# A change to a kernel

A Trainium2 kernel in Tile. Each change is traced through the code before it is run; then its result is given, and at the end why.

## The reference

~~~python
import jax, jax.numpy as jnp
from jax import lax
import numpy as np
D_MODEL = 1024
BATCH = 1
SEQ = 4096
DEPTH = 1
DEC_BATCH = 1
DEC_SEQ = 64
PAST_LEN = 1024
CHUNK = 64
SUB = 16
N_SUB = CHUNK // SUB
GLA_HEADS = 4
GLA_V = D_MODEL // 2
GLA_K = GLA_V // 2
GLA_DK = GLA_K // GLA_HEADS
GLA_DV = GLA_V // GLA_HEADS
GATE_RANK = 16
GATE_TAU = 16.0
HGRN_HEADS = 4
HGRN_W = D_MODEL - GLA_V
HGRN_D = HGRN_W // HGRN_HEADS
D_MIX = GLA_V + HGRN_W
IN_SPLITS = (GLA_K, GLA_K, GLA_V, GLA_V, GATE_RANK, HGRN_W, HGRN_W, HGRN_W, HGRN_W)
IN_COLS = sum(IN_SPLITS)
EPS = 1e-6
kernel_name = 'hymba_gla_hgrn2_stream_step'
def rms_norm(x, g):
    xf = x.astype(jnp.float32)
    y = xf * lax.rsqrt(jnp.mean(xf * xf, axis=-1, keepdims=True) + EPS)
    return (y * g.astype(jnp.float32)).astype(x.dtype)
def chunked_gla(q, k, v, g, s0):
    B, T, H, K = q.shape
    V = v.shape[-1]
    out_dtype = v.dtype
    pad = (-T) % CHUNK
    n = (T + pad) // CHUNK
    def to_chunks(a):
        a = jnp.pad(a.astype(jnp.float32), ((0, 0), (0, pad), (0, 0), (0, 0)))
        return a.reshape(B, n, CHUNK, H, a.shape[-1]).transpose(1, 0, 3, 2, 4)
    pos = jnp.arange(CHUNK)
    off_mask = pos[None, None, :] < (jnp.arange(N_SUB) * SUB)[:, None, None]
    diag_mask = jnp.tril(jnp.ones((SUB, SUB), dtype=bool))[:, :, None]
    def step(S, inp):
        qc, kc, vc, gc = inp
        b = jnp.cumsum(gc, axis=2)
        o_inter = jnp.einsum('bhck,bhkv->bhcv', qc * jnp.exp(b), S)
        qs = qc.reshape(B, H, N_SUB, SUB, K)
        ks = kc.reshape(B, H, N_SUB, SUB, K)
        vs = vc.reshape(B, H, N_SUB, SUB, V)
        bs = b.reshape(B, H, N_SUB, SUB, K)
        r = bs[:, :, :, 0] - gc.reshape(B, H, N_SUB, SUB, K)[:, :, :, 0]
        q_off = qs * jnp.exp(bs - r[:, :, :, None])
        k_off = kc[:, :, None] * jnp.exp(jnp.minimum(r[:, :, :, None] - b[:, :, None], 0.0))
        a_off = jnp.where(off_mask, jnp.einsum('bhnlk,bhnsk->bhnls', q_off, k_off), 0.0)
        diff = bs[:, :, :, :, None] - bs[:, :, :, None]
        decay = jnp.exp(jnp.where(diag_mask, diff, -jnp.inf))
        a_diag = jnp.einsum('bhntsk,bhnsk->bhnts', qs[:, :, :, :, None] * decay, ks)
        o_intra = (jnp.einsum('bhnls,bhsv->bhnlv', a_off, vc)
                   + jnp.einsum('bhnts,bhnsv->bhntv', a_diag, vs))
        b_last = b[:, :, -1]
        S_new = (S * jnp.exp(b_last)[..., None]
                 + jnp.einsum('bhck,bhcv->bhkv', kc * jnp.exp(b_last[:, :, None] - b), vc))
        return S_new, o_inter + o_intra.reshape(B, H, CHUNK, V)
    S, o = lax.scan(step, s0.astype(jnp.float32),
                    (to_chunks(q), to_chunks(k), to_chunks(v), to_chunks(g)))
    o = o.transpose(1, 0, 3, 2, 4).reshape(B, n * CHUNK, H, V)[:, :T]
    return o.astype(out_dtype), S
def mixer_layer(x, c, s_gla, s_hgrn, w_ada, b_ada, g_pre, w_in, w_alpha, b_alpha,
                g_on_gla, lb, g_on_hgrn, w_out, g_post):
    B, T, _ = x.shape
    mod = jnp.einsum('bd,de->be', c, w_ada) + b_ada
    shift, scale, gate = jnp.split(mod, 3, axis=-1)
    h = rms_norm(x, g_pre) * (1 + scale[:, None]) + shift[:, None]
    p = jnp.einsum('btd,de->bte', h, w_in)
    q_a, k_a, v_a, z_a, a_lr, q_h, f_h, i_h, z_h = jnp.split(
        p, np.cumsum(IN_SPLITS)[:-1].tolist(), axis=-1)
    log_alpha = jax.nn.log_sigmoid(
        (jnp.einsum('btr,rk->btk', a_lr, w_alpha) + b_alpha).astype(jnp.float32)) / GATE_TAU
    o_a, s_a = chunked_gla(
        q_a.reshape(B, T, GLA_HEADS, GLA_DK) * GLA_DK ** -0.5,
        k_a.reshape(B, T, GLA_HEADS, GLA_DK),
        v_a.reshape(B, T, GLA_HEADS, GLA_DV),
        log_alpha.reshape(B, T, GLA_HEADS, GLA_DK), s_gla)
    f = lb + (1.0 - lb) * jax.nn.sigmoid(f_h.astype(jnp.float32))
    o_h, s_h = chunked_gla(
        jax.nn.silu(q_h).reshape(B, T, HGRN_HEADS, HGRN_D),
        (1.0 - f).reshape(B, T, HGRN_HEADS, HGRN_D),
        i_h.reshape(B, T, HGRN_HEADS, HGRN_D),
        jnp.log(f).reshape(B, T, HGRN_HEADS, HGRN_D), s_hgrn)
    o_a = rms_norm(o_a, g_on_gla).reshape(B, T, GLA_V) * jax.nn.silu(z_a)
    o_h = rms_norm(o_h, g_on_hgrn).reshape(B, T, HGRN_W) * jax.nn.silu(z_h)
    o = jnp.einsum('bte,ed->btd', jnp.concatenate([o_a, o_h], axis=-1), w_out)
    y = x + gate[:, None] * rms_norm(o, g_post)
    return y, s_a, s_h
def setup_inputs(seed: int = 0) -> dict:
    key = jax.random.key(seed)
    ks = jax.random.split(key, 20)
    nrm = jax.random.normal
    f32 = jnp.float32
    return {
        'x_prompt': nrm(ks[0], (BATCH, SEQ, D_MODEL), f32),
        'x_sample': nrm(ks[1], (DEC_BATCH, DEC_SEQ, D_MODEL), f32),
        'c_prompt': nrm(ks[2], (BATCH, D_MODEL), f32),
        'c_sample': nrm(ks[3], (DEC_BATCH, D_MODEL), f32),
        'state_gla': 0.3 * nrm(ks[4], (DEPTH, DEC_BATCH, GLA_HEADS, GLA_DK, GLA_DV), f32),
        'state_hgrn': 0.3 * nrm(ks[5], (DEPTH, DEC_BATCH, HGRN_HEADS, HGRN_D, HGRN_D), f32),
        'w_ada': 0.5 * D_MODEL ** -0.5 * nrm(ks[6], (DEPTH, D_MODEL, 3 * D_MODEL), f32),
        'b_ada': 0.02 * nrm(ks[7], (DEPTH, 3 * D_MODEL), f32),
        'g_pre': 1.0 + 0.05 * nrm(ks[8], (DEPTH, D_MODEL), f32),
        'w_in': D_MODEL ** -0.5 * nrm(ks[9], (DEPTH, D_MODEL, IN_COLS), f32),
        'w_alpha': GATE_RANK ** -0.5 * nrm(ks[10], (DEPTH, GATE_RANK, GLA_K), f32),
        'b_alpha': 0.1 * nrm(ks[11], (DEPTH, GLA_K), f32),
        'g_onorm_gla': 1.0 + 0.05 * nrm(ks[12], (DEPTH, GLA_DV), f32),
        'hgrn_lb_logits': 0.3 * nrm(ks[13], (DEPTH + 1, HGRN_W), f32),
        'g_onorm_hgrn': 1.0 + 0.05 * nrm(ks[14], (DEPTH, HGRN_D), f32),
        'w_out': D_MIX ** -0.5 * nrm(ks[15], (DEPTH, D_MIX, D_MODEL), f32),
        'g_post': 1.0 + 0.05 * nrm(ks[16], (DEPTH, D_MODEL), f32),
    }
def reference(x_prompt, x_sample, c_prompt, c_sample, state_gla, state_hgrn, w_ada, b_ada, g_pre,
              w_in, w_alpha, b_alpha, g_onorm_gla, hgrn_lb_logits, g_onorm_hgrn, w_out, g_post):
    lower_bounds = jnp.cumsum(jax.nn.softmax(hgrn_lb_logits.astype(jnp.float32), axis=0), axis=0)
    bp = x_prompt.shape[0]
    zero_gla = jnp.zeros((bp, GLA_HEADS, GLA_DK, GLA_DV), jnp.float32)
    zero_hgrn = jnp.zeros((bp, HGRN_HEADS, HGRN_D, HGRN_D), jnp.float32)
    yp, ys = x_prompt, x_sample
    gla_p, hgrn_p, gla_s, hgrn_s = [], [], [], []
    for l in range(DEPTH):
        wl = (w_ada[l], b_ada[l], g_pre[l], w_in[l], w_alpha[l], b_alpha[l], g_onorm_gla[l],
              lower_bounds[l], g_onorm_hgrn[l], w_out[l], g_post[l])
        yp, sa, sh = mixer_layer(yp, c_prompt, zero_gla, zero_hgrn, *wl)
        gla_p.append(sa)
        hgrn_p.append(sh)
        ys, sa, sh = mixer_layer(ys, c_sample, state_gla[l], state_hgrn[l], *wl)
        gla_s.append(sa)
        hgrn_s.append(sh)
    new_gla_prompt = jnp.stack(gla_p).astype(x_prompt.dtype)
    new_hgrn_prompt = jnp.stack(hgrn_p).astype(x_prompt.dtype)
    new_gla_sample = jnp.stack(gla_s).astype(state_gla.dtype)
    new_hgrn_sample = jnp.stack(hgrn_s).astype(state_hgrn.dtype)
    return (yp, ys, new_gla_prompt, new_hgrn_prompt, new_gla_sample, new_hgrn_sample)
_drawn_inputs = setup_inputs
def setup_inputs(seed=0):
    import zlib
    import numpy as np
    out = dict(_drawn_inputs(seed))
    spreads = {}
    factors = {'state_gla': 2.837, 'state_hgrn': 6.958, 'g_onorm_gla': 3.762, 'g_onorm_hgrn': 3.771}
    for name, (base, spread) in spreads.items():
        noise = np.random.default_rng([zlib.crc32(name.encode()), seed]).standard_normal(out[name].shape)
        drawn = base * np.exp(spread * noise) if base else spread * noise
        out[name] = __import__('jax').numpy.asarray(drawn.astype(out[name].dtype))
    for name, factor in factors.items():
        out[name] = (out[name] * factor).astype(out[name].dtype)
    return out
~~~

## The kernel

This version passes the check below. Parts that the changes do not touch are left out, as marked.

~~~python
from contextlib import ExitStack
import concourse.bass as bass
import concourse.tile as tile
from concourse import mybir
F32 = mybir.dt.float32
F32R = mybir.dt.float32r
I32 = mybir.dt.int32
U8 = mybir.dt.uint8
AF = mybir.ActivationFunctionType
ALU = mybir.AluOpType
PSUM = bass.MemoryType.PSUM
DRAM = bass.MemoryType.DRAM
P = 128
D = 1024
KT = D // P
GROUP = 256
EPS = 1e-6
TAU = 16.0
C_QA, C_VA, C_ZA, C_AL, C_QH, C_FH, C_IH, C_ZH = 0, 512, 1024, 1536, 1552, 2064, 2576, 3088
NLOW = 5
class Kernel:
    def __init__(self, ctx, tc, t):
        self.ctx, self.tc, self.nc, self.t = ctx, tc, tc.nc, t
        self.seq = t["x_prompt"].shape[1]
        self.dec = t["x_sample"].shape[1]
        n = self.seq // GROUP
        self.groups = []
        for g in range(n):
            tl = [("p", g * GROUP + j * P, P, j * P) for j in range(GROUP // P)]
            if g == n - 1:
                tl.append(("s", 0, self.dec, GROUP))
            self.groups.append(tl)
        self.ng = n
    def pool(self, ctx, name, bufs=1, space=None):
        kw = {} if space is None else {"space": space}
        return ctx.enter_context(self.tc.tile_pool(name=name, bufs=bufs, **kw))
    BANKS = {"pj": 3, "tp": 1, "at": 2, "o": 1, "ms": 1}
    def ps(self, tag):
        return self.pp.tile([P, 512], F32, name=f"ps_{tag}", bufs=self.BANKS[tag])
    def tokens(self, g):
        return sum(r for _, _, r, _ in self.groups[g])
    def rstd(self, ms, n):
        nc = self.nc
        r, w = ms.shape[0], ms.shape[1]
        yt = self.small.tile([P, 4], F32, name="nwt_y")
        ut = self.small.tile([P, 4], F32, name="nwt_u")
        y, u = yt[:r, :w], ut[:r, :w]
        yi = yt.bitcast(I32)[:r, :w]
        nc.vector.tensor_scalar(ms, ms, 1.0 / n, EPS, ALU.mult, ALU.add)
        nc.vector.tensor_scalar(yi, ms.bitcast(I32), 1, None, ALU.logical_shift_right)
        nc.vector.tensor_scalar(yi, yi, -1.0, float(0x5F3759DF), ALU.mult, ALU.add)
        for _ in range(3):
            nc.vector.scalar_tensor_tensor(u, y, -0.5, y, ALU.mult, ALU.mult)
            nc.vector.tensor_tensor(u, u, ms, ALU.mult)
            nc.vector.scalar_tensor_tensor(y, u, 1.5, y, ALU.add, ALU.mult)
        return y
    def split(self, hi, lo, src):
        self.nc.scalar.copy(hi, src)
        self.nc.vector.tensor_tensor(lo, src, hi.bitcast(F32), ALU.subtract)
    def load_w(self, kt, pieces, tag="wu", stage=None):
        nc = self.nc
        w = sum(n for _, n in pieces)
        st = stage() if stage else self.wstage.tile([P, 528], F32, name="wst")
        o = 0
        for c, n in pieces:
            nc.sync.dma_start(st[:, o : o + n], self.t["w_in"][0, kt * P : (kt + 1) * P, c : c + n])
            o += n
        u = self.wunit(tag)
        self.split(u[:, :w], u[:, w : 2 * w], st[:, :w])
        return u[:, : 2 * w].rearrange("p (two c) -> p two c", two=2)
    def wunit(self, tag):
        return self.wpool.tile([P, 1056 if tag == "wv" else 1024], F32R, name=tag, bufs=8 if tag == "wv" else 16)
    def setup(self):
        nc, t, ctx = self.nc, self.t, self.ctx
        c = self.pool(ctx, "const")
        self.small = self.pool(ctx, "small", 4)
# ... lines 77 to 84 left out
        for g, tl in enumerate(self.groups):
            self.h_d.append(dram.tile([P, KT, self.tokens(g)], F32, name=f"h_d{g}"))
            self.oa_d.append([dram.tile([r, 512], F32, name=f"oa_d{g}_{j}") for j, (_, _, r, _) in enumerate(tl)])
            self.oh_d.append([dram.tile([r, 512], F32, name=f"oh_d{g}_{j}") for j, (_, _, r, _) in enumerate(tl)])
        self.gate_d = dram.tile([2, D], F32, name="gate_d")
        self.gate_p = dram.tile([8, 512], F32, name="gate_p")
        nc.scalar.preload_act_table_set("natural_log_exp_and_others")
        self.ident = c.tile([P, P], F32, name="ident")
        self.col = col = c.tile([P, 52], F32, name="col")
        self.c4 = c.tile([P, KT, 4], F32R, name="c4")
        self.gs = c.tile([P, KT, 2], F32, name="gs")
        self.sh = c.tile([P, KT, 2], F32, name="sh")
        self.mask = c.tile([P, NLOW, 64], U8, name="mask")
        self.dmask = c.tile([P, 2, 64], F32, name="dmask")
        self.balpha = col[:, 40:42]
        self.lb = c.tile([P, 4], F32, name="lb")
        self.oml = c.tile([P, 4], F32, name="oml")
        self.wal = c.tile([80, 256], F32R, name="wal")
        self.ats = [c.tile([P, 80], F32R, name=f"at{i}") for i in range(3)]
        with ExitStack() as s:
            one = self.pool(s, "setup")
            ap = self.pool(s, "ada", 3)
            rows = one.tile([52, P], F32, name="rows")
            v = lambda a: a.rearrange("(k p) -> k p", p=P)
            nc.sync.dma_start(rows[0:8], v(t["c_prompt"][0]))
            nc.sync.dma_start(rows[8:16], v(t["c_sample"][0]))
            nc.sync.dma_start(self.ident, t["ident"])
            pr = self.ps("tp")
            nc.tensor.transpose(pr[:, :16], rows[:16], self.ident[:16, :16])
            nc.vector.tensor_copy(col[:, :16], pr[:, :16])
            cT = col[:, 0:16].rearrange("p (s k) -> p k s", s=2)
            self.split(self.c4[:, :, 0:2], self.c4[:, :, 2:4], cT)
# ... lines 117 to 126 left out
            make = lambda n: ap.tile([P, D], F32R, name=n, bufs=3)
            for i, e in enumerate((1, 0)):
                pas = self.ada(lambda: ap.tile([P, D], F32, name="ada_st", bufs=4), make, e * D)
                am = ap.tile([4, D], F32, name="am", bufs=1)
# ... lines 131 to 135 left out
                m4 = ap.tile([P, KT, 4], F32, name="m4", bufs=1)
# ... lines 137 to 145 left out
    def setup_late(self):
# ... lines 147 to 153 left out
        nc.scalar.activation(e0, e0, AF.Exp)
        nc.vector.tensor_tensor(mx, e0[:, 0:4], e0[:, 4:8], ALU.add)
        nc.vector.reciprocal(mx, mx)
        nc.vector.tensor_tensor(self.lb, e0[:, 0:4], mx, ALU.mult)
        nc.vector.tensor_scalar(self.oml, self.lb, -1.0, 1.0, ALU.mult, ALU.add)
        war = self.etile()[:80, :256]
        nc.gpsimd.memset(war, 0.0)
        for i in range(3):
            nc.sync.dma_start(war[32 * i : 32 * i + 16], t["w_alpha"][0])
        wa = self.wal
        nc.vector.tensor_copy(wa, war)
        nc.vector.tensor_tensor(wa[32:64], war[32:64], wa[32:64].bitcast(F32), ALU.subtract)
        for a in self.ats:
            nc.gpsimd.memset(a.bitcast(F32), 0.0)
        m32 = self.etile().bitcast(I32)[:, : NLOW * 64].rearrange("p (l j) -> p l j", l=NLOW)
        nc.sync.dma_start(m32, t["mask"])
        nc.gpsimd.tensor_copy(self.mask, m32)
        nc.sync.dma_start(self.dmask, t["dmask"])
    def ada(self, stage, make, c0):
        nc = self.nc
        pas = [self.ps("pj") for _ in range(2)]
        for kt in range(KT):
            st = stage()
            nc.sync.dma_start(st, self.t["w_ada"][0, kt * P : (kt + 1) * P, c0 : c0 + D])
            hi, lo = make("ogh"), make("ogl")
            self.split(hi, lo, st)
            for i, u in enumerate((hi, lo)):
                for n in range(2):
                    nc.tensor.matmul(
                        pas[n][:4], self.c4[:, kt, :], u[:, n * 512 : n * 512 + 512],
                        start=kt == 0 and i == 0, stop=kt == KT - 1 and i == 1,
                    )
        return pas
    def gate_rows(self):
        nc, t = self.nc, self.t
        sts = [self.xp.tile([P, D], F32, name="xt", bufs=2) for _ in range(2)]
        slots = [st[:, i * 512 : i * 512 + 512] for st in sts for i in range(2)]
        LOAD, SPLIT = 3, 4
# ... lines 192 to 229 left out
    def x_begin(self, g):
        self.xs = {}
        for j in range(2):
            self.x_norm(g, j)
    def x_norm(self, g, j):
        nc, t = self.nc, self.t
        kind, r0, r, _ = self.groups[g][j]
        xt = self.xp.tile([P, D], F32, name="xt", bufs=2)
        junk = self.etile() if j == 2 else self.hp.tile([P, 2, GROUP], F32, name="hf", bufs=4).rearrange("p k c -> p (k c)")
        junk = junk.bitcast(mybir.dt.bfloat16)
        ss = self.small.tile([P, 1], F32, name="x_ss")
        src = t["x_prompt"] if kind == "p" else t["x_sample"]
# ... lines 242 to 246 left out
    def x_turn(self, g):
        nc = self.nc
        tl = self.groups[g]
        T = self.tokens(g)
        self.hf = hf = [self.hp.tile([P, 2, T], F32, name="hf", bufs=4) for _ in range(4)]
# ... lines 252 to 277 left out
    def load_hf(self, g):
        self.hf = [self.hp.tile([P, 2, self.tokens(g)], F32, name="hf", bufs=4) for _ in range(4)]
        for i in range(4):
            self.nc.sync.dma_start(self.hf[i], self.h_d[g][:, 2 * i : 2 * i + 2, :])
    def split_h(self):
        out = []
        T = self.hf[0].shape[2]
        for i in range(4):
            hi = self.hp.tile([P, 2, T], F32R, name="hh", bufs=5)
            lo = self.hp.tile([P, 2, T], F32R, name="hl", bufs=5)
            self.split(hi, lo, self.hf[i])
            out.append((hi, lo))
        return lambda k: (out[k // 2][0][:, k % 2, :], out[k // 2][1][:, k % 2, :])
    def proj_feat(self, ps, W, c0, h, T):
        n = 3 * KT
        i = 0
        for kt in range(KT):
            hi, lo = h(kt)
            wh, wl = W[kt][:, 0, c0 : c0 + P], W[kt][:, 1, c0 : c0 + P]
            for a, b in ((wh, hi), (wh, lo), (wl, hi)):
                self.nc.tensor.matmul(ps[:, :T], a, b, start=i == 0, stop=i == n - 1)
                i += 1
    def proj_tok(self, ps, W, c0, c1, h, o, r):
        n = 3 * KT
        i = 0
        for kt in range(KT):
            hi, lo = h(kt)
            hi, lo = hi[:, o : o + r], lo[:, o : o + r]
            wh, wl = W[kt][:, 0, c0:c1], W[kt][:, 1, c0:c1]
            for a, b in ((hi, wh), (hi, wl), (lo, wh)):
                self.nc.tensor.matmul(ps[:r, : c1 - c0], a, b, start=i == 0, stop=i == n - 1)
                i += 1
            if kt == 3:
                yield
    def attend(self, X, Q, K, F, rest, vs, S, CL, C, G, NS, done):
        nc, ap = self.nc, self.ap
        hf = CL // 2
        VG = C * G
        NH = VG * NS
        L = CL.bit_length() - 1
        Fv = F.rearrange("p g (j two) -> p g two j", two=2)
        Fe, Fo = Fv[:, :, 0, :], Fv[:, :, 1, :]
        def over_s(a):
            return a.unsqueeze(1).to_broadcast([P, NS, *a.shape[1:]])
        nc.vector.tensor_tensor(X[:, :, :, 2, :hf], X[:, :, :, 1, :hf], over_s(Fo), ALU.mult)
        if rest is None:
            A = ap.tile([P, C * 4, CL], F32, name="A", bufs=1)[:CL]
            T_tile = lambda l, n: ap.tile([P, VG, n], F32, name=f"T{l}", tag=f"T{2 - l % 2}", bufs=1)
        else:
            A = rest[:CL, : 4 * CL].rearrange("p (h t) -> p h t", t=CL)
            o_T = lambda n: 4 * CL + VG * (CL - 2 * n)
            T_tile = lambda l, n: rest[:, o_T(n) : o_T(n) + VG * n].rearrange("p (g b) -> p g b", b=n)
        for pr in range(NH // 2):
            pa = self.ps("at")[:CL, : 6 * hf].rearrange("p (h q j) -> p h q j", h=2, q=3)
            if NS == 2:
                nc.tensor.matmul(pa, K[:, pr, :], X[:, :, pr, :, :hf], start=True, stop=True)
            else:
                for i in range(2):
                    nc.tensor.matmul(
                        pa[:, i], K[:, 2 * pr + i, :], X[:, 0, 2 * pr + i, :, :hf], start=True, stop=True
                    )
            Av = A[:, 2 * pr : 2 * pr + 2, :].rearrange("p h (j two) -> p h two j", two=2)
            for i in range(2):
                nc.vector.tensor_tensor(Av[:, i], pa[:, i, 0:2, :], self.dmask[:CL, :, :hf], ALU.mult)
            nc.vector.copy_predicated(
                Av[:, :, 1, :], self.mask[:CL, 0, :hf].unsqueeze(1).to_broadcast([CL, 2, hf]), pa[:, :, 2, :]
            )
            if pr % 2 == 1:
                yield
        Ke = K.rearrange("p g (j two) -> p g two j", two=2)[:, :, 0, :]
        nc.vector.tensor_tensor(Ke, Ke, Fo, ALU.mult)
        Qv = Q[:, :, :, :CL].rearrange("p s g (j two) -> p s g two j", two=2)
        nc.vector.tensor_tensor(Qv[:, :, :, 1, :], X[:, :, :, 2, :hf], over_s(Fe), ALU.mult)
        nc.vector.tensor_tensor(Qv[:, :, :, 0, :], X[:, :, :, 0, :hf], over_s(Fe), ALU.mult)
        T = T_tile(1, hf)
        nc.vector.tensor_tensor(T, Fe, Fo, ALU.mult)
        yield
        for l in range(1, L):
            m = 1 << l
            nb = CL // (2 * m)
            Q2 = Q[:, :, :, :CL].rearrange("p s g (b two m) -> p s g b two m", two=2, m=m)[:, :, :, :, 1, :]
            K1 = K.rearrange("p g (b two m) -> p g b two m", two=2, m=m)[:, :, :, 0, :]
            pa = self.ps("at")[:CL, : NH * hf].rearrange("p (h j) -> p h j", h=NH)
            if m < 32:
                for g in range(VG):
                    nc.tensor.matmul(
                        pa[:, g * NS : (g + 1) * NS, :].rearrange("p s (b m) -> p s b m", m=m),
                        K[:, g, :], Q2[:, :, g], start=True, stop=True,
                    )
            else:
                for b in range(nb):
                    s0 = 2 * m * b
                    for g in range(VG):
# ... lines 371 to 373 left out
                        )
            Tv = T.rearrange("p g (b two) -> p g two b", two=2)
            Tf, Ts = Tv[:, :, 0, :], Tv[:, :, 1, :]
            Tfb = Tf.unsqueeze(3).to_broadcast([P, VG, nb, m])
            nc.vector.tensor_tensor(K1, K1, Ts.unsqueeze(3).to_broadcast([P, VG, nb, m]), ALU.mult)
            if NS == 1:
                nc.vector.tensor_tensor(Q2[:, 0], Q2[:, 0], Tfb, ALU.mult)
            else:
                for s in range(NS):
                    q = Q2[64 * s : 64 * s + 64, s]
                    nc.vector.tensor_tensor(q, q, Tfb[64 * s : 64 * s + 64], ALU.mult)
            Tn = T_tile(l + 1, nb)
            nc.vector.tensor_tensor(Tn, Tf, Ts, ALU.mult)
            T = Tn
            if m < 32:
                nc.vector.copy_predicated(
                    A.rearrange("p h (b two m) -> p h b two m", two=2, m=m)[:, :, :, 1, :],
                    self.mask[:CL, l, :hf].rearrange("p (b m) -> p b m", m=m).unsqueeze(1)
                    .to_broadcast([CL, NH, nb, m]),
                    pa.rearrange("p h (b m) -> p h b m", m=m),
                )
            else:
                for b in range(nb):
                    s0 = 2 * m * b
                    nc.scalar.copy(
                        A[s0 : s0 + m, :, s0 + m : s0 + 2 * m], pa[s0 : s0 + m, :, b * m : (b + 1) * m]
                    )
            yield
        w = P // NS
        for c in range(C):
            St = S[0]
            pk = self.ps("tp")[:CL, : G * P].rearrange("p (g k) -> p g k", g=G)
            for g in range(G):
                nc.tensor.transpose(pk[:, g, :], K[:, c * G + g, :], self.ident)
            kT = ap.tile([P, G, P], F32, name="kT", bufs=1)
# ... lines 409 to 418 left out
            junk = ap.tile([P, P], mybir.dt.bfloat16, name="sq", bufs=1)[:CL]
            ss = self.small.tile([P, 4], F32, name="o_ss")[:CL]
# ... lines 421 to 431 left out
            Sn = ap.tile([P, G, P], F32, name="S", bufs=2)
            if St is None:
                nc.vector.tensor_copy(Sn, pd)
            else:
                for g in range(G):
                    nc.vector.scalar_tensor_tensor(
                        Sn[:, g, :], St[:, g, :], T[:, c * G + g, 0:1], pd[:, g, :], ALU.mult, ALU.add
                    )
            S[0] = Sn
# ... lines 441 to 443 left out
    @staticmethod
    def state_ap(a, G, NS):
        return a[0, 0].rearrange("(g s) k v -> (s k) g v", s=NS)
    def open_recurrence(self, ctx):
        nc = self.nc
        self.ap = self.pool(ctx, "rec")
        self.Xg = self.ap.tile([P, 8, 3, 64], F32, name="Xg")
        self.Qg = self.ap.tile([P, 8, P], F32, name="Qg")
        for a in (self.Xg, self.Qg):
            nc.gpsimd.memset(a[0:64, 4:], 0.0)
            nc.gpsimd.memset(a[64:128, :4], 0.0)
    def rec_tiles(self, tl, G, NS):
        nc = self.nc
        out = []
        for C, CL in ((2, P), (1, self.dec))[: len(tl) - 1]:
            n = C * G * NS
            if C == 2:
                X, Q, A = self.Xg, self.Qg, None
                K = self.ap.tile([P, C, G, CL], F32, name=f"K{G}", tag="K", bufs=2)
                F = self.ap.tile([P, C, G, CL], F32, name=f"F{G}", tag="F", bufs=1)
            else:
                a, b = [self.xp.tile([P, D], F32, name="xt", bufs=2) for _ in range(2)]
                X = a[:, :384].rearrange("p (n q j) -> p n q j", q=3, j=32)
                Q = a[:, 384:640].rearrange("p (n t) -> p n t", t=64)
                K = a[:, 640 : 640 + G * CL].rearrange("p (c g t) -> p c g t", c=C, g=G)
                F = b[:, : G * CL].rearrange("p (c g t) -> p c g t", c=C, g=G)
                A = b[:, 256:]
                if NS == 2:
                    nc.gpsimd.memset(a[:, :640], 0.0)
            Xv = X[:, :n].rearrange("p (s c g) q j -> p s c g q j", s=NS, c=C)
            Qv = Q[:, :n].rearrange("p (s g) t -> p s g t", s=NS)
            out.append((C, CL, Xv, Qv, K, F, A))
        return out
    def proj_gla(self, g, h):
        nc = self.nc
        tl = self.groups[g]
        T = self.tokens(g)
        W = self.W1
        sets = self.rec_tiles(tl, 2, 2)
        o_of = (0, GROUP)
        for b in range(2):
            pq = self.ps("pj")
            self.proj_feat(pq, W["qk"], b * P, h, T)
            for (C, CL, X, _, _, _, _), o in zip(sets, o_of):
                for s in range(2):
                    rr = slice(64 * s, 64 * s + 64)
                    nc.scalar.activation(
                        X[rr, s, :, b, 0:2, :],
                        pq[rr, o : o + C * CL].rearrange("p (c j two) -> p c two j", c=C, two=2),
                        AF.Copy, scale=0.125,
                    )
            yield
        for b in range(2):
            pk = self.ps("pj")
            self.proj_feat(pk, W["qk"], 256 + b * P, h, T)
            for (C, CL, _, _, K, _, _), o in zip(sets, o_of):
# ... lines 500 to 502 left out
        def z_part(j, c0, c1, n):
            _, _, r, o = tl[j]
            pz = self.ps("pj")
            for _ in self.proj_tok(pz, W["z"], c0, c1, h, o, r):
                pass
            if c0 > 0:
                es.append(self.etile()[:r])
            e = es[j][:, c0 : c0 + n]
            nc.scalar.activation(e, pz[:r, :n], AF.Exp, scale=-1.0)
# ... lines 512 to 515 left out
        aT = self.ap.tile([80, T], F32R, name="aT", bufs=1)
        for j, (_, _, r, o) in enumerate(tl):
# ... lines 518 to 525 left out
        for j, (_, _, r, o) in enumerate(tl):
# ... lines 527 to 533 left out
        for j, (_, _, r, o) in enumerate(tl):
# ... lines 535 to 542 left out
            for b in range(2):
                pz = self.ps("pj")[:, :T]
                nc.tensor.matmul(pz, self.wal[:, b * P : (b + 1) * P], aT, start=True, stop=True)
                t1 = self.ap.tile([P, T], F32, name="g1", bufs=1)
                t2 = self.ap.tile([P, T], F32, name="g2", bufs=1)
# ... lines 548 to 560 left out
    def vtile(self, j):
        return self.ap.tile([P, 512], F32, name="v" if j < 2 else "vsm", bufs=2 if j < 2 else 1)
    def etile(self):
        return self.ep.tile([P, 512], F32, name="e", bufs=5)
    def attend_group(self, g, S, Ss, res, G, NS, scratch, out_p, out_s):
        nc = self.nc
        sets, vs, es = res
        def run(i):
            C, CL, X, Q, K, F, A = sets[i]
            j0 = 2 * i
            def done(c, po, rs):
                if es:
                    o = es[j0 + c]
                    for h in range(4):
                        oh = o[:, h * P : (h + 1) * P]
                        nc.vector.scalar_tensor_tensor(oh, po[:, h, :], rs[:, h : h + 1], oh, ALU.mult, ALU.mult)
                else:
                    o = self.etile()[:CL]
                    ov = o.rearrange("p (h v) -> p h v", h=4)
                    nc.vector.tensor_tensor(ov, po, rs.unsqueeze(2).to_broadcast([CL, 4, P]), ALU.mult)
                nc.sync.dma_start(scratch[g][j0 + c], o)
            yield from self.attend(
                X.rearrange("p s c g q j -> p s (c g) q j"), Q, K.rearrange("p c g t -> p (c g) t"),
                F.rearrange("p c g t -> p (c g) t"), A, vs[j0:], S if i == 0 else Ss, CL, C, G, NS, done,
            )
        main = run(0)
        if g < self.ng - 1:
            yield from main
            return
        sample = run(1)
        left = 2 + (self.dec.bit_length() - 2)
        for _ in main:
            if left > 0:
                next(sample)
                left -= 1
            yield
        assert left == 0
        nc.sync.dma_start(self.state_ap(out_p, G, NS), S[0])
        St = self.ap.tile([P, G, P], F32, name="S", bufs=2)
        nc.sync.dma_start(St, self.state_ap(Ss[0], G, NS))
        Ss[0] = St
        yield from sample
        nc.sync.dma_start(self.state_ap(out_s, G, NS), Ss[0])
    def proj_hgrn(self, g, h):
        nc = self.nc
        tl = self.groups[g]
        T = self.tokens(g)
        W = self.W2
        sets = self.rec_tiles(tl, 4, 1)
        o_of = (0, GROUP)
        for b in range(4):
            pq = self.ps("pj")
            self.proj_feat(pq, W["q"], b * P, h, T)
            sg = self.ap.tile([P, T], F32, name="g1" if b % 2 else "g2", bufs=1)
            nc.scalar.activation(sg, pq[:, :T], AF.Sigmoid)
            for (C, CL, X, _, _, _, _), o in zip(sets, o_of):
                two = lambda a: a[:, o : o + C * CL].rearrange("p (c j two) -> p c two j", c=C, two=2)
                nc.vector.tensor_tensor(X[:, 0, :, b, 0:2, :], two(pq), two(sg), ALU.mult)
            yield
        for b in range(4):
            pf = self.ps("pj")
            self.proj_feat(pf, W["f"], b * P, h, T)
            sg = self.ap.tile([P, T], F32, name="g1" if b % 2 else "g2", bufs=1)
            nc.scalar.activation(sg, pf[:, :T], AF.Sigmoid)
            for (C, CL, _, _, K, F, _), o in zip(sets, o_of):
                f, k = F[:, :, b, :], K[:, :, b, :]
                nc.vector.tensor_scalar(
                    f, sg[:, o : o + C * CL].rearrange("p (c t) -> p c t", c=C),
                    self.oml[:, b : b + 1], self.lb[:, b : b + 1], ALU.mult, ALU.add,
                )
                nc.vector.tensor_scalar(k, f, -1.0, 1.0, ALU.mult, ALU.add)
            yield
        vs = []
        for j, (_, _, r, o) in enumerate(tl):
            pv = self.ps("pj")
            yield from self.proj_tok(pv, W["i"], 0, 512, h, o, r)
            v = self.vtile(j)
            nc.scalar.copy(v[:r], pv[:r])
            vs.append(v)
            yield
        return sets, vs, []
    def z_tile(self, h, r, o):
        nc = self.nc
        pz = self.ps(self.z_bank)
        for _ in self.proj_tok(pz, self.W3["z"], 0, 512, h, o, r):
            yield
        e = self.etile()[:r]
        nc.scalar.activation(e, pz[:r], AF.Sigmoid)
        nc.vector.tensor_tensor(e, pz[:r], e, ALU.mult)
        self.zq.append(e)
        yield
    def load_wout(self):
        nc = self.nc
        Wo = []
        for kt in range(KT):
            gcol = self.col[:, 50 + kt // 4 : 51 + kt // 4]
            us = []
            for n in range(2):
                st = self.wstage.tile([P, 528], F32, name="wst")[:, :512]
# ... lines 660 to 666 left out
    def phase3(self, tiles, zgen):
        nc, t = self.nc, self.t
        with ExitStack() as s:
            one = self.pool(s, "p3one")
            ap = self.pool(s, "p3a")
            gg = one.tile([P, 2, D], F32, name="gg")
# ... lines 673 to 675 left out
            def load(i):
                g, j, (kind, r0, r, o) = tiles[i]
                og = ap.tile([P, D], F32, name="og", bufs=2)
                nc.sync.dma_start(og[:r, :512], self.oa_d[g][j])
                nc.sync.dma_start(og[:r, 512:], self.oh_d[g][j])
                xt = self.xp.tile([P, D], F32, name="xt", bufs=2)
                src = t["x_prompt"] if kind == "p" else t["x_sample"]
                nc.sync.dma_start(xt[:r], src[0, r0 : r0 + r, :])
                return og, xt
            def turn(i, og):
                r = tiles[i][2][2]
                e = self.zq.pop(0)
                nc.vector.tensor_tensor(og[:r, 512:], og[:r, 512:], e, ALU.mult)
                hi = ap.tile([P, D], F32R, name="ogh", bufs=2).rearrange("p (k c) -> p k c", k=KT)
                lo = ap.tile([P, D], F32R, name="ogl", bufs=2).rearrange("p (k c) -> p k c", k=KT)
                for q, tag in enumerate(("tp", "ms")):
                    pt = self.ps(tag).rearrange("p (k c) -> p k c", k=4)
                    for k in range(4):
                        nc.tensor.transpose(
                            pt[:, k, :r], og[:r, (4 * q + k) * P : (4 * q + k + 1) * P], self.ident[:r, :r]
                        )
                    self.split(hi[:, 4 * q : 4 * q + 4, :r], lo[:, 4 * q : 4 * q + 4, :r], pt[:, :, :r])
                return hi, lo
# ... lines 699 to 702 left out
            for i in range(n):
# ... lines 704 to 711 left out
                ss = self.small.tile([P, 2], F32, name="y_ss")[:r]
                y = ap.tile([P, D], F32, name="y", bufs=2)
# ... lines 714 to 733 left out
    def weave(main, sides):
        sides = [s for s in sides if s is not None]
        res = None
        while True:
            try:
                next(main)
            except StopIteration as e:
                res = e.value
                break
            for s in sides:
                next(s, None)
        for s in sides:
            for _ in s:
                pass
        return res
    def run(self):
# ... lines 750 to 752 left out
        with ExitStack() as rec:
# ... lines 754 to 763 left out
            }
            S, Ss = [None], [t["state_gla"]]
            side = None
            def prep_x(g):
                self.x_begin(g)
                yield
                yield from self.x_turn(g)
            def prep_h(g):
                self.load_hf(g)
                yield
            for g in range(ng):
                prep = prep_x(g + 1) if g + 1 < ng else prep_h(0)
                res = self.weave(self.proj_gla(g, h), [side, prep])
                h = self.split_h()
                side = self.attend_group(g, S, Ss, res, 2, 2, self.oa_d, t["new_gla_p"], t["new_gla_s"])
                for _ in range(3):
                    next(side)
            self.W2 = {
                "q": [self.load_w(k, [(C_QH, 512)]) for k in range(KT)],
                "f": [self.load_w(k, [(C_FH, 512)], "wv") for k in range(KT)],
                "i": [self.load_w(k, [(C_IH, 512)]) for k in range(KT)],
            }
            S, Ss = [None], [t["state_hgrn"]]
            gate = self.gate_rows()
            for g in range(ng):
                prep = prep_h((g + 1) % ng)
                res = self.weave(self.proj_hgrn(g, h), [side, prep, gate if g in (1, 2, 3) else None])
                h = self.split_h()
                side = self.attend_group(g, S, Ss, res, 4, 1, self.oh_d, t["new_hgrn_p"], t["new_hgrn_s"])
                for _ in range(3):
                    next(side)
            self.order3 = ["wv"] * 8 + ["wu"] * 8
            self.W3 = {"z": [self.load_w(k, [(C_ZH, 512)]) for k in range(KT)]}
# ... lines 797 to 800 left out
            def zrun():
                hh = h
                for i, (g, j, (_, _, r, o)) in enumerate(tiles):
                    if j == 0 and i > 0:
                        hh = self.split_h()
                    if j == 0 and g + 1 < ng:
                        self.load_hf(g + 1)
                    for _ in self.z_tile(hh, r, o):
                        yield 0
                    yield 1
            zg = zrun()
            def until(n):
                while len(self.zq) < n:
                    next(zg)
                    yield
            self.weave(until(4), [side])
        def zone():
            while True:
                if next(zg, None) is None:
                    return
                k = len(self.zq)
                while len(self.zq) == k:
                    if next(zg, None) is None:
                        return
                yield
        self.z_bank = "at"
        self.phase3(tiles, zone())
def hybrid_kernel(tc, t):
    with ExitStack() as ctx:
        Kernel(ctx, tc, t).run()
def shape_constants():
    import numpy as np
    s = np.arange(P)[:, None]
    j = np.arange(P // 2)[None, :]
    mask = np.stack(
        [((s // (2 << l) == j // (1 << l)) & (s % (2 << l) < (1 << l))) for l in range(NLOW)], axis=1
    ).astype(np.int32)
    dmask = np.stack([s == 2 * j, s == 2 * j + 1], axis=1).astype(np.float32)
    return {"mask": mask, "dmask": dmask, "ident": np.eye(P, dtype=np.float32)}
_INS = [
    "x_prompt", "x_sample", "c_prompt", "c_sample", "state_gla", "state_hgrn", "w_ada", "b_ada", "g_pre",
    "w_in", "w_alpha", "b_alpha", "g_onorm_gla", "hgrn_lb_logits", "g_onorm_hgrn", "w_out", "g_post",
]
def _outs(inputs):
    return [
        ("y_prompt", inputs["x_prompt"].shape),
        ("y_sample", inputs["x_sample"].shape),
        ("new_gla_p", (1, 1, 4, 64, 128)),
        ("new_hgrn_p", (1, 1, 4, 128, 128)),
        ("new_gla_s", (1, 1, 4, 64, 128)),
        ("new_hgrn_s", (1, 1, 4, 128, 128)),
    ]
def kernel(**inputs):
# ... lines 854 to 861 left out
    for n, a in {**data, **shape_constants()}.items():
        arrays[f"in_{n}_dram"] = a
        aps[n] = nc.dram_tensor(f"in_{n}_dram", a.shape, _mybir.dt.from_np(a.dtype), kind="ExternalInput").ap()
    outs = _outs(data)
    for n, shape in outs:
        aps[n] = nc.dram_tensor(f"out_{n}_dram", shape, F32, kind="ExternalOutput").ap()
# ... lines 868 to 872 left out
~~~

## The check

Each version is built for the chip and then run in the instruction-level simulator with its race detector on. The run must end, and the outputs must be finite and agree with the reference within bounds. A version can fail by a data race, a semaphore race, a deadlock, NaN or inf, wrong values, a read of memory that it has not written, or a refusal by the build. The simulator fills memory that was never written with NaN and refuses most reads of bytes that still belong to an earlier tile. Tile gives a tile its slot at its first write; tiles of one tag take their slots in the order in which the code first writes them, while other ready work may be reordered; a deadlock over slots is found when the kernel is built.

## Change 1, to the kernel above

~~~diff
--- before.py
+++ after.py
@@ -17,7 +17,7 @@
 EPS = 1e-6
 TAU = 16.0
 C_QA, C_VA, C_ZA, C_AL, C_QH, C_FH, C_IH, C_ZH = 0, 512, 1024, 1536, 1552, 2064, 2576, 3088
-NLOW = 5
+NLOW = 4
 class Kernel:
     def __init__(self, ctx, tc, t):
         self.ctx, self.tc, self.nc, self.t = ctx, tc, tc.nc, t
@@ -49,7 +49,7 @@
         nc.vector.tensor_scalar(ms, ms, 1.0 / n, EPS, ALU.mult, ALU.add)
         nc.vector.tensor_scalar(yi, ms.bitcast(I32), 1, None, ALU.logical_shift_right)
         nc.vector.tensor_scalar(yi, yi, -1.0, float(0x5F3759DF), ALU.mult, ALU.add)
-        for _ in range(3):
+        for _ in range(4):
             nc.vector.scalar_tensor_tensor(u, y, -0.5, y, ALU.mult, ALU.mult)
             nc.vector.tensor_tensor(u, u, ms, ALU.mult)
             nc.vector.scalar_tensor_tensor(y, u, 1.5, y, ALU.add, ALU.mult)
@@ -95,7 +95,8 @@
         self.gs = c.tile([P, KT, 2], F32, name="gs")
         self.sh = c.tile([P, KT, 2], F32, name="sh")
         self.mask = c.tile([P, NLOW, 64], U8, name="mask")
-        self.dmask = c.tile([P, 2, 64], F32, name="dmask")
+        self.pair = c.tile([P, 64, 2], F32, name="pair")
+        self.even = c.tile([P, 1], F32, name="even")
         self.balpha = col[:, 40:42]
         self.lb = c.tile([P, 4], F32, name="lb")
         self.oml = c.tile([P, 4], F32, name="oml")
@@ -168,7 +169,8 @@
         m32 = self.etile().bitcast(I32)[:, : NLOW * 64].rearrange("p (l j) -> p l j", l=NLOW)
         nc.sync.dma_start(m32, t["mask"])
         nc.gpsimd.tensor_copy(self.mask, m32)
-        nc.sync.dma_start(self.dmask, t["dmask"])
+        nc.sync.dma_start(self.pair, t["pair"])
+        nc.sync.dma_start(self.even, t["even"])
     def ada(self, stage, make, c0):
         nc = self.nc
         pas = [self.ps("pj") for _ in range(2)]
@@ -317,38 +319,57 @@
         L = CL.bit_length() - 1
         Fv = F.rearrange("p g (j two) -> p g two j", two=2)
         Fe, Fo = Fv[:, :, 0, :], Fv[:, :, 1, :]
-        def over_s(a):
-            return a.unsqueeze(1).to_broadcast([P, NS, *a.shape[1:]])
-        nc.vector.tensor_tensor(X[:, :, :, 2, :hf], X[:, :, :, 1, :hf], over_s(Fo), ALU.mult)
         if rest is None:
-            A = ap.tile([P, C * 4, CL], F32, name="A", bufs=1)[:CL]
+            Af = ap.tile([P, C * 4, CL], F32, name="A", bufs=1)
             T_tile = lambda l, n: ap.tile([P, VG, n], F32, name=f"T{l}", tag=f"T{2 - l % 2}", bufs=1)
         else:
-            A = rest[:CL, : 4 * CL].rearrange("p (h t) -> p h t", t=CL)
+            Af = rest[:, : 4 * CL].rearrange("p (h t) -> p h t", t=CL)
             o_T = lambda n: 4 * CL + VG * (CL - 2 * n)
             T_tile = lambda l, n: rest[:, o_T(n) : o_T(n) + VG * n].rearrange("p (g b) -> p g b", b=n)
-        for pr in range(NH // 2):
-            pa = self.ps("at")[:CL, : 6 * hf].rearrange("p (h q j) -> p h q j", h=2, q=3)
-            if NS == 2:
-                nc.tensor.matmul(pa, K[:, pr, :], X[:, :, pr, :, :hf], start=True, stop=True)
-            else:
-                for i in range(2):
-                    nc.tensor.matmul(
-                        pa[:, i], K[:, 2 * pr + i, :], X[:, 0, 2 * pr + i, :, :hf], start=True, stop=True
-                    )
-            Av = A[:, 2 * pr : 2 * pr + 2, :].rearrange("p h (j two) -> p h two j", two=2)
-            for i in range(2):
-                nc.vector.tensor_tensor(Av[:, i], pa[:, i, 0:2, :], self.dmask[:CL, :, :hf], ALU.mult)
-            nc.vector.copy_predicated(
-                Av[:, :, 1, :], self.mask[:CL, 0, :hf].unsqueeze(1).to_broadcast([CL, 2, hf]), pa[:, :, 2, :]
+        A = Af[:CL]
+        def two(a):
+            return a.rearrange("p g (j two) -> p g two j", two=2)
+        q = X[:, :VG]
+        D0 = Af[:, :VG]
+        D1 = X[:, VG : 2 * VG] if NS == 2 else Q[:, 0, :, :CL]
+        dd = self.small.tile([P, 4, 8], F32, name="dd", bufs=2)[:CL, :, :NH]
+        qo, Ke = two(q)[:, :, 1], two(K)[:, :, 0]
+        def turn(src, dst):
+            for c in range(0, VG, 4):
+                n = min(4, VG - c)
+                pt = self.ps("at")[:CL, : n * P]
+                for i in range(n):
+                    nc.tensor.transpose(pt[:, i * P : (i + 1) * P], src[:, c + i, :], self.ident)
+                nc.vector.tensor_reduce(
+                    dst[:, c * NS : (c + n) * NS], pt.rearrange("p (h k) -> p h k", k=P // NS),
+                    mybir.AxisListType.X, ALU.add,
+                )
+        nc.vector.tensor_tensor(D0, q, K, ALU.mult)
+        yield
+        turn(D0, dd[:, 0])
+        nc.vector.tensor_tensor(qo, qo, Fo, ALU.mult)
+        nc.vector.tensor_tensor(two(D1)[:, :, 0], qo, Ke, ALU.mult)
+        yield
+        turn(D1, dd[:, 1])
+        even = self.even[:CL]
+        nc.vector.tensor_scalar(dd[:, 2], dd[:, 0], even, None, ALU.mult)
+        nc.vector.tensor_tensor(dd[:, 0], dd[:, 0], dd[:, 2], ALU.subtract)
+        nc.vector.scalar_tensor_tensor(dd[:, 3], dd[:, 1], even, dd[:, 0], ALU.mult, ALU.add)
+        nc.vector.tensor_tensor(
+            A.rearrange("p h (j two) -> p h j two", two=2),
+            self.pair[:CL, :hf, :].unsqueeze(1).to_broadcast([CL, NH, hf, 2]),
+            dd[:, 2:4].rearrange("p two h -> p h two").unsqueeze(2).to_broadcast([CL, NH, hf, 2]),
+            ALU.mult,
+        )
+        yield
+        nc.vector.tensor_tensor(Ke, Ke, Fo, ALU.mult)
+        for s in range(NS):
+            rr = slice(64 * s, 64 * s + 64) if NS == 2 else slice(0, P)
+            nc.vector.tensor_tensor(
+                Q[rr, s, :, :CL].rearrange("p g (j two) -> p g j two", two=2),
+                q[rr].rearrange("p g (j two) -> p g j two", two=2),
+                Fe[rr].unsqueeze(3).to_broadcast([rr.stop - rr.start, VG, hf, 2]), ALU.mult,
             )
-            if pr % 2 == 1:
-                yield
-        Ke = K.rearrange("p g (j two) -> p g two j", two=2)[:, :, 0, :]
-        nc.vector.tensor_tensor(Ke, Ke, Fo, ALU.mult)
-        Qv = Q[:, :, :, :CL].rearrange("p s g (j two) -> p s g two j", two=2)
-        nc.vector.tensor_tensor(Qv[:, :, :, 1, :], X[:, :, :, 2, :hf], over_s(Fe), ALU.mult)
-        nc.vector.tensor_tensor(Qv[:, :, :, 0, :], X[:, :, :, 0, :hf], over_s(Fe), ALU.mult)
         T = T_tile(1, hf)
         nc.vector.tensor_tensor(T, Fe, Fo, ALU.mult)
         yield
@@ -388,7 +409,7 @@
             if m < 32:
                 nc.vector.copy_predicated(
                     A.rearrange("p h (b two m) -> p h b two m", two=2, m=m)[:, :, :, 1, :],
-                    self.mask[:CL, l, :hf].rearrange("p (b m) -> p b m", m=m).unsqueeze(1)
+                    self.mask[:CL, l - 1, :hf].rearrange("p (b m) -> p b m", m=m).unsqueeze(1)
                     .to_broadcast([CL, NH, nb, m]),
                     pa.rearrange("p h (b m) -> p h b m", m=m),
                 )
@@ -447,11 +468,11 @@
     def open_recurrence(self, ctx):
         nc = self.nc
         self.ap = self.pool(ctx, "rec")
-        self.Xg = self.ap.tile([P, 8, 3, 64], F32, name="Xg")
+        self.Xg = self.ap.tile([P, 8, P], F32, name="Xg")
         self.Qg = self.ap.tile([P, 8, P], F32, name="Qg")
-        for a in (self.Xg, self.Qg):
-            nc.gpsimd.memset(a[0:64, 4:], 0.0)
-            nc.gpsimd.memset(a[64:128, :4], 0.0)
+        nc.gpsimd.memset(self.Xg[:, 4:], 0.0)
+        nc.gpsimd.memset(self.Qg[0:64, 4:], 0.0)
+        nc.gpsimd.memset(self.Qg[64:128, :4], 0.0)
     def rec_tiles(self, tl, G, NS):
         nc = self.nc
         out = []
@@ -463,16 +484,14 @@
                 F = self.ap.tile([P, C, G, CL], F32, name=f"F{G}", tag="F", bufs=1)
             else:
                 a, b = [self.xp.tile([P, D], F32, name="xt", bufs=2) for _ in range(2)]
-                X = a[:, :384].rearrange("p (n q j) -> p n q j", q=3, j=32)
-                Q = a[:, 384:640].rearrange("p (n t) -> p n t", t=64)
-                K = a[:, 640 : 640 + G * CL].rearrange("p (c g t) -> p c g t", c=C, g=G)
+                X = a[:, :256].rearrange("p (n t) -> p n t", t=64)
+                Q = a[:, 256:512].rearrange("p (n t) -> p n t", t=64)
+                K = a[:, 512 : 512 + G * CL].rearrange("p (c g t) -> p c g t", c=C, g=G)
                 F = b[:, : G * CL].rearrange("p (c g t) -> p c g t", c=C, g=G)
                 A = b[:, 256:]
-                if NS == 2:
-                    nc.gpsimd.memset(a[:, :640], 0.0)
-            Xv = X[:, :n].rearrange("p (s c g) q j -> p s c g q j", s=NS, c=C)
+                nc.gpsimd.memset(a[:, :512], 0.0)
             Qv = Q[:, :n].rearrange("p (s g) t -> p s g t", s=NS)
-            out.append((C, CL, Xv, Qv, K, F, A))
+            out.append((C, CL, X, Qv, K, F, A))
         return out
     def proj_gla(self, g, h):
         nc = self.nc
@@ -485,13 +504,9 @@
             pq = self.ps("pj")
             self.proj_feat(pq, W["qk"], b * P, h, T)
             for (C, CL, X, _, _, _, _), o in zip(sets, o_of):
-                for s in range(2):
-                    rr = slice(64 * s, 64 * s + 64)
-                    nc.scalar.activation(
-                        X[rr, s, :, b, 0:2, :],
-                        pq[rr, o : o + C * CL].rearrange("p (c j two) -> p c two j", c=C, two=2),
-                        AF.Copy, scale=0.125,
-                    )
+                nc.scalar.activation(
+                    X[:, b : 2 * C : 2], pq[:, o : o + C * CL].rearrange("p (c t) -> p c t", c=C), AF.Copy, scale=0.125
+                )
             yield
         for b in range(2):
             pk = self.ps("pj")
@@ -580,7 +595,7 @@
                     nc.vector.tensor_tensor(ov, po, rs.unsqueeze(2).to_broadcast([CL, 4, P]), ALU.mult)
                 nc.sync.dma_start(scratch[g][j0 + c], o)
             yield from self.attend(
-                X.rearrange("p s c g q j -> p s (c g) q j"), Q, K.rearrange("p c g t -> p (c g) t"),
+                X, Q, K.rearrange("p c g t -> p (c g) t"),
                 F.rearrange("p c g t -> p (c g) t"), A, vs[j0:], S if i == 0 else Ss, CL, C, G, NS, done,
             )
         main = run(0)
@@ -588,7 +603,7 @@
             yield from main
             return
         sample = run(1)
-        left = 2 + (self.dec.bit_length() - 2)
+        left = 4 + (self.dec.bit_length() - 2)
         for _ in main:
             if left > 0:
                 next(sample)
@@ -614,8 +629,8 @@
             sg = self.ap.tile([P, T], F32, name="g1" if b % 2 else "g2", bufs=1)
             nc.scalar.activation(sg, pq[:, :T], AF.Sigmoid)
             for (C, CL, X, _, _, _, _), o in zip(sets, o_of):
-                two = lambda a: a[:, o : o + C * CL].rearrange("p (c j two) -> p c two j", c=C, two=2)
-                nc.vector.tensor_tensor(X[:, 0, :, b, 0:2, :], two(pq), two(sg), ALU.mult)
+                part = lambda a: a[:, o : o + C * CL].rearrange("p (c t) -> p c t", c=C)
+                nc.vector.tensor_tensor(X[:, b : 4 * C : 4], part(pq), part(sg), ALU.mult)
             yield
         for b in range(4):
             pf = self.ps("pj")
@@ -776,7 +791,7 @@
                 res = self.weave(self.proj_gla(g, h), [side, prep])
                 h = self.split_h()
                 side = self.attend_group(g, S, Ss, res, 2, 2, self.oa_d, t["new_gla_p"], t["new_gla_s"])
-                for _ in range(3):
+                for _ in range(4):
                     next(side)
             self.W2 = {
                 "q": [self.load_w(k, [(C_QH, 512)]) for k in range(KT)],
@@ -790,7 +805,7 @@
                 res = self.weave(self.proj_hgrn(g, h), [side, prep, gate if g in (1, 2, 3) else None])
                 h = self.split_h()
                 side = self.attend_group(g, S, Ss, res, 4, 1, self.oh_d, t["new_hgrn_p"], t["new_hgrn_s"])
-                for _ in range(3):
+                for _ in range(4):
                     next(side)
             self.order3 = ["wv"] * 8 + ["wu"] * 8
             self.W3 = {"z": [self.load_w(k, [(C_ZH, 512)]) for k in range(KT)]}
@@ -833,10 +848,11 @@
     s = np.arange(P)[:, None]
     j = np.arange(P // 2)[None, :]
     mask = np.stack(
-        [((s // (2 << l) == j // (1 << l)) & (s % (2 << l) < (1 << l))) for l in range(NLOW)], axis=1
+        [((s // (2 << l) == j // (1 << l)) & (s % (2 << l) < (1 << l))) for l in range(1, NLOW + 1)], axis=1
     ).astype(np.int32)
-    dmask = np.stack([s == 2 * j, s == 2 * j + 1], axis=1).astype(np.float32)
-    return {"mask": mask, "dmask": dmask, "ident": np.eye(P, dtype=np.float32)}
+    i = np.arange(2)[None, None, :]
+    pair = ((s[..., None] // 2 == j[..., None]) & (s[..., None] % 2 <= i)).astype(np.float32)
+    return {"mask": mask, "pair": pair, "even": (s % 2 == 0).astype(np.float32), "ident": np.eye(P, dtype=np.float32)}
 _INS = [
     "x_prompt", "x_sample", "c_prompt", "c_sample", "state_gla", "state_hgrn", "w_ada", "b_ada", "g_pre",
     "w_in", "w_alpha", "b_alpha", "g_onorm_gla", "hgrn_lb_logits", "g_onorm_hgrn", "w_out", "g_post",
~~~

### Trace

1. The diff by hunk.
- `NLOW` goes from 5 to 4, so `self.mask` and `m32` shrink.
- `rstd`: four Newton trips instead of three.
- Const tiles: `dmask` becomes `pair` [P,64,2] and `even` [P,1], with two DMAs in `setup_late`.
- `attend`: the level-0 matmuls are replaced by products `D0` and `D1`, PE transposes into tag `at`, `tensor_reduce` into a new `small` tile `dd`, and one product that writes `A`; `Q` is then written per half.
- Mask index becomes `l - 1`.
- `open_recurrence`, `rec_tiles`: `Xg` is [P,8,P], the sample views move inside `a`, and the memsets change.
- `proj_gla`, `proj_hgrn`: X is written in natural time order. `attend_group` passes X whole.
- `left` starts at 4 instead of 2, and `next(side)` runs 4 times instead of 3.
- `shape_constants` changes to match.

2. Masks. `if m < 32` admits m = 2, 4, 8, 16, hence l = 1..4 and index 0..3 in a tile of 4. `range(1, NLOW + 1)` builds exactly those levels in that order. The visible loop `for n, a in {**data, **shape_constants()}.items()` makes an input per key, so `t["pair"]` and `t["even"]` exist with shapes [128,64,2] and [128,1], equal to the tiles. `rstd` gains one Newton trip on the same finite values.

3. X indices. GLA main has C=2, G=2, CL=128: `X[:, b : 2 * C : 2]` is {b, b+2}, which is c*2+b and matches K viewed as `(c g)`. GLA sample has X [P,4,64], and `X[:, b:2:2]` is one row against a [P,1,64] source. HGRN main: `X[:, b:8:4]` = {b, b+4} = c*4+b. HGRN sample: `X[:, b:4:4]` is one row. Sample layout in `a`: X 0..255, Q 256..511, K 512..767 at G=4; D=1024 holds it.

4. Is every byte that the transposes read written? `D0 = Af[:, :VG]` is filled whole by `q*K`. For D1 only even columns are written. In GLA main the odd ones come from `memset(self.Xg[:, 4:], 0.0)`, and `proj_gla` writes only rows 0..3. In both samples `memset(a[:, :512], 0.0)` now runs without a condition, covering X rows 2..3 and the HGRN Q. In HGRN main D1 is `Q[:, 0, :, :CL]` on `Qg`, whose odd columns hold the last GLA Q: own halves written by the new per-half products, other halves zeroed by `memset(self.Qg[0:64, 4:])` and `[64:128, :4]`. All are written and finite, being q times decays. Their row sums land on odd partitions of `dd[:, 1]` and are multiplied by `even` = 0, giving 0.

5. Arithmetic of the diagonal pairs. `dd[:,0]` on partition t is q_t·k_t. `dd[:,1]` on t=2j is (q_{2j+1} Fo_j)·k_{2j}, since `qo` takes Fo before D1 and `Ke` has not yet taken it. Then dd2 is the even diagonal, dd0 keeps the odd diagonal, and dd3 = dd1 on even partitions, dd0 on odd ones. With `pair` (s//2==j and s%2<=i): i=0 picks s=2j with dd2. For i=1, s=2j takes dd1 and s=2j+1 takes the odd diagonal. The removed code put q_odd·k_odd on s=2j+1 and the Fo product on s=2j under mask 0. Every cell agrees, and the zeros elsewhere are written by the same product.

6. Head order. In `turn` with NS=2, column i*128 + s*64 + k reduces to h = 2i+s, and levels use `pa[:, g * NS : (g + 1) * NS]`, the same order. NS=1, VG=8: c=0 fills heads 0..3 and c=4 heads 4..7. NS=2, VG=2: n=2, columns 0..255, heads 0..3. `dd[..., :NH]` is full in each case before its first read.

7. Q. The old odd part was q·Fo·Fe and the even part q·Fe. New q odd already contains Fo, and `Fe` is broadcast over both, so the values agree. In GLA the foreign half must be zero: set once by memset, and the level loop multiplies only `Q2[64 * s : 64 * s + 64, s]`. D1 never touches Qg while NS=2, so the zeros survive until HGRN, where Q is written over all partitions.

8. Operand legality. The A write reads `dd` as h step 1, j step 0, two step 8, three free dims on tensor_tensor. Is that too many? The passing HGRN product `two(pq)` is c step 128, two step 1, j step 2, also three free dims that do not merge. Half products start both SBUF inputs and the output at partition 64, so no differing quadrants arise. `turn` writes fp32 transposes of at most 4*128 = 512 columns, one bank, and VectorE takes one PSUM input there. Each transpose is complete in itself, so clearing written-bits loses no sum. `even` is a [P,1] fp32 pointer scalar on `dd`. Nothing asks GpSimd for PSUM. The positional order of `tensor_reduce(dst, src, axis, op)` appears nowhere else in the print, and the Trainium skill does not say; this remains a small doubt.

9. Generator counts. `attend` now yields after D0, after D1, after A and after T: 4. The old count was 2+1 = 3 for NH=8 and 1+1 = 2 for NH=4. The sample at dec=64 has L=6, levels 1..5: 4+5 = 9, and `left` = 4 + (7-2) = 9, so it stops just before `St = S[0]`, where `Ss[0] = St` must come first. Main at CL=128 gives 4+6 = 10 yields before `St = S[0]`, enough for `assert left == 0`.

10. Is Xg or F overwritten early? The next `proj_*` starts after 4 `next(side)`, each also advancing the sample once. The fourth yield follows `tensor_tensor(T, Fe, Fo)`, the last read of F, and the Q write, the last read of X. So single-buffer F has no later reader in program order behind its successor's write.

11. Slots. A (bufs=1) is first written at D0. Its predecessor is finished, because `weave` drains `side` before the new `attend_group`; D0's transposes and the later overwrite are accesses of one tile, which Tile orders. `dd` has two slots for main and sample, each dead after the A write. `at` tiles are read by the reduction immediately, so two banks rotate. No wait cycle appears.

12. Space. Xg drops from 1536 to 1024 words per partition, 2048 bytes less. `dd` adds 2*128 bytes, `even` 4 plus padding, mask loses 64, and pair equals dmask. In setup and phase 3, without Xg, growth is a few hundred bytes; totals cannot be formed because those blocks are partly left out.

13. Left-out lines of `attend` (371 to 373, 409 to 418, 421 to 431, 441 to 443) might name `over_s` or `Qv`; nothing printed indicates it.

14. Weighing: the riskiest new access is the transpose of D1's unwritten odd columns, closed by the memsets in `open_recurrence` and `rec_tiles` and by the factor `even`. The values, head order and yield counts agree. The forecast is a pass, with the remaining doubt on the call form of `tensor_reduce` and unseen space totals.

Verdict before the run: it passes the check (chance of passing: 88 in 100).

### Result

The version passed the check.

## Why change 1 passed

A near version gave wrong values:

~~~text
output 0 (1, 4096, 1024): relative error 2.916e-01 (under 2e-2 is asked for); farthest at (0, 3773, 760): -0.46388524770736694 for 4.815260887145996
output 1 (1, 64, 1024): relative error 7.977e-07 (under 2e-2 is asked for); farthest at (0, 59, 130): -1.5008777379989624 for -1.5008890628814697
output 2 (1, 1, 4, 64, 128): relative error 1.043e-06 (under 2e-2 is asked for); farthest at (0, 0, 1, 29, 1): -34.14448165893555 for -34.14459991455078
output 3 (1, 1, 4, 128, 128): relative error 1.055e-06 (under 2e-2 is asked for); farthest at (0, 0, 0, 94, 63): -2.4323158264160156 for -2.432325601577759
[cut]
~~~

From that version to this one:

~~~diff
--- before.py
+++ after.py
@@ -50,5 +50,5 @@
         nc.vector.tensor_scalar(yi, ms.bitcast(I32), 1, None, ALU.logical_shift_right)
         nc.vector.tensor_scalar(yi, yi, -1.0, float(0x5F3759DF), ALU.mult, ALU.add)
-        for _ in range(3):
+        for _ in range(4):
             nc.vector.scalar_tensor_tensor(u, y, -0.5, y, ALU.mult, ALU.mult)
             nc.vector.tensor_tensor(u, u, ms, ALU.mult)
@@ -792,5 +792,5 @@
                 h = self.split_h()
                 side = self.attend_group(g, S, Ss, res, 2, 2, self.oa_d, t["new_gla_p"], t["new_gla_s"])
-                for _ in range(3):
+                for _ in range(4):
                     next(side)
             self.W2 = {
@@ -806,5 +806,5 @@
                 h = self.split_h()
                 side = self.attend_group(g, S, Ss, res, 4, 1, self.oh_d, t["new_hgrn_p"], t["new_hgrn_s"])
-                for _ in range(3):
+                for _ in range(4):
                     next(side)
             self.order3 = ["wv"] * 8 + ["wu"] * 8
~~~

The easiest place to break was the hand-over of `Xg`, one persistent tile. `attend` now reads X until its Q product, after the third yield and before the fourth. The four `next(side)` calls issue that product before `weave` advances the next projection.

With `range(3)`, `weave` runs `next(main)` first: `X[:, b : 2 * C : 2]` (in HGRN `X[:, b : 4 * C : 4]`) for b=0 overwrites rows 0 and 2 (0 and 4). Only then does the side form Q, which in those rows comes from the next projection's q. Tile orders accesses as the code issues them, so this is an ordered overwrite: wrong values, no race.

The message fits: output 0 is off by 2.916e-01. States 2 and 3 stay near 1e-6, since K, F and v never use q. Output 1 is right because the sample's X lies in its own `xt` tile. The old kernel was safe with three: main has NH=8, so two yields in the pair loop and one after T put all X reads before the third.

The rule comes from the code and Tile's program-order tracking. The fourth Newton trip likely plays no part: with three, outputs 1 to 3 already agree to about 1e-6.

On a chip. No chip run of this version is shown, and a pass in the simulator leaves that open.

The trace in hindsight. Step 10 decided it: the fourth yield follows "the Q write, the last read of X". Step 14 nevertheless ranked D1's odd columns riskiest, not this count.

Step 10, "each also advancing the sample once": true only in the last group; the others take `yield from main`. Step 4, "hold the last GLA Q": true only for the first HGRN group; later ones hold the previous HGRN Q, also finite.

The recounts hold: 4+5 = 9 = `left`, 4+6 = 10 main yields before `St = S[0]`, 2048 bytes saved in Xg, 256 added by `dd`. The pass settles for this build and simulator the `tensor_reduce` call form of step 8 and the space of step 12. Steps 12 and 13 rested partly on left-out lines.

To carry over. When a change adds a yield to a generator that still reads a persistent tile, recount the `next` calls made before the next writer of that tile and check that the last read falls within them.
